# A change to a kernel

A Trainium2 kernel in Tile. Each change is traced through the code before it is run; then its result is given, and at the end why.

## The inputs

From the reference program:

~~~python
D_MODEL = 1024
BATCH = 1
SEQ = 1024
DEPTH = 1
N_ATTN_HEADS = 8
HEAD_DIM = 64
ATTN_WIDTH = N_ATTN_HEADS * HEAD_DIM
N_CONV_GROUPS = 8
CONV_GROUP_DIM = 64
CONV_WIDTH = N_CONV_GROUPS * CONV_GROUP_DIM
CONV_KSIZE = 3
D_FF = 2816
Q_BLOCK = 128
N_SUBLAYERS = 3
N_MOD = 3
EPS = 1e-6
FFN_RES_WEIGHT = 0.5
MIX_IN_WIDTH = 3 * CONV_WIDTH + 3 * ATTN_WIDTH + 2 * D_MODEL
kernel_name = "hybrid_shortconv_stickbreaking_macaron_block"
_drawn_inputs = setup_inputs
def setup_inputs(seed: int = 0) -> dict:
    key = jax.random.key(seed)
    ks = jax.random.split(key, 24)
    f32 = jnp.float32
    L, D = DEPTH, D_MODEL
    def nrm(k, shape, s):
        return jax.random.normal(k, shape, f32) * s
    return {
        "x": nrm(ks[0], (BATCH, SEQ, D), 1.0),
        "c": nrm(ks[1], (BATCH, D), 1.0),
        "w_ada": nrm(ks[2], (L, D, N_SUBLAYERS * N_MOD * D), 0.5 * D ** -0.5),
        "b_ada": nrm(ks[3], (L, N_SUBLAYERS * N_MOD * D), 0.02),
        "norm1_g": 1.0 + nrm(ks[4], (L, D), 0.02),
        "ffn1_w_gu": nrm(ks[5], (L, D, 2 * D_FF), D ** -0.5),
        "ffn1_w_down": nrm(ks[6], (L, D_FF, D), D_FF ** -0.5),
        "norm2_g": 1.0 + nrm(ks[7], (L, D), 0.02),
        "w_mix_in": nrm(ks[8], (L, D, MIX_IN_WIDTH), D ** -0.5),
        "b_merge": nrm(ks[9], (L, 2, D), 0.02),
        "conv_w": nrm(ks[10], (L, CONV_KSIZE, CONV_WIDTH), CONV_KSIZE ** -0.5),
        "w_conv_out": nrm(ks[11], (L, CONV_WIDTH, D), CONV_WIDTH ** -0.5),
        "w_attn_out": nrm(ks[12], (L, ATTN_WIDTH, D), ATTN_WIDTH ** -0.5),
        "w_out": nrm(ks[13], (L, D, D), D ** -0.5),
        "norm3_g": 1.0 + nrm(ks[14], (L, D), 0.02),
        "ffn2_w_gu": nrm(ks[15], (L, D, 2 * D_FF), D ** -0.5),
        "ffn2_w_down": nrm(ks[16], (L, D_FF, D), D_FF ** -0.5),
        "final_g": 1.0 + nrm(ks[17], (D,), 0.02),
    }
def setup_inputs(seed=0):
    import zlib
    import numpy as np
    out = dict(_drawn_inputs(seed))
    spreads = {}
    factors = {'norm1_g': 8.0,
     'norm2_g': 7.217,
     'b_merge': 8.0,
     'norm3_g': 64.0,
     'final_g': 8.093,
     'w_attn_out': 3.04}
    for name, (base, spread) in spreads.items():
        noise = np.random.default_rng([zlib.crc32(name.encode()), seed]).standard_normal(out[name].shape)
        drawn = base * np.exp(spread * noise) if base else spread * noise
        out[name] = __import__('jax').numpy.asarray(drawn.astype(out[name].dtype))
    for name, factor in factors.items():
        out[name] = (out[name] * factor).astype(out[name].dtype)
    return out
~~~

## The kernel

This version passes the check below.

~~~python
from contextlib import ExitStack
import concourse.bass as bass
import concourse.tile as tile
from concourse import mybir
from concourse._compat import with_exitstack
F32 = mybir.dt.float32
F32R = mybir.dt.float32r
AF = mybir.ActivationFunctionType
ALU = mybir.AluOpType
P = 128
T = 1024
D = 1024
KT = D // P
HALF = 512
FF = 2816
NF = FF // P
NH = 8
EPS = 1e-6
NEG = -1.0e30
C_BADA, C_N1, C_N2, C_N3, C_FG, C_BM, C_CW, C_END = 0, 72, 80, 88, 96, 104, 120, 132
BANKS = {"za": 2, "fb": 3, "dn": 2, "st": 1}
PAGES = {"R": 8, "U": 16, "H": 8, "WR": 3, "WS": 11}
GB_PLAN = (2, 0, 1, 0, 1, 0, 2, 2)
LNEXP = "natural_log_exp_and_others"
def hcols(h):
    return slice(h * HALF, (h + 1) * HALF)
@with_exitstack
def block_kernel(
    ctx: ExitStack,
    tc: tile.TileContext,
    xT: bass.AP,
    c_row: bass.AP,
    vecs: bass.AP,
    w_ada: bass.AP,
    w_gu1: bass.AP,
    w_dn1: bass.AP,
    w_mix: bass.AP,
    w_v: bass.AP,
    w_co: bass.AP,
    w_ao: bass.AP,
    w_o: bass.AP,
    w_gu2: bass.AP,
    w_dn2: bass.AP,
    outT: bass.AP,
    stages: int = 9,
):
    nc = tc.nc
    dma = nc.sync.dma_start
    act = nc.scalar.activation
    cp = ctx.enter_context(tc.tile_pool(name="cp", bufs=1))
    big = ctx.enter_context(tc.tile_pool(name="big", bufs=8))
    tp = ctx.enter_context(tc.tile_pool(name="tp", bufs=2))
    ps = ctx.enter_context(tc.tile_pool(name="ps", bufs=1, space=bass.MemoryType.PSUM))
    dram = ctx.enter_context(tc.tile_pool(name="dram", bufs=1, space=bass.MemoryType.DRAM))
    def page(tag, name, dt=F32):
        return big.tile([P, T], dt, tag=tag, bufs=PAGES[tag], name=name)
    def bank(tag, name):
        return ps.tile([P, HALF], F32, tag=tag, bufs=BANKS[tag], name=name)
    def tmp(tag, name, dt=F32):
        return tp.tile([P, HALF], dt, tag=tag, bufs=2, name=name)
    def split(raw, name, tag="WS", lo=nc.vector):
        wh = page(tag, f"{name}h", F32R)
        wl = page(tag, f"{name}l", F32R)
        nc.scalar.copy(out=wh, in_=raw)
        lo.tensor_tensor(out=wl, in0=raw, in1=wh.bitcast(F32), op=ALU.subtract)
        return wh, wl
    def load_split(src, name, tag="WS", lo=nc.vector):
        raw = page("WR", f"{name}r")
        dma(out=raw, in_=src)
        return split(raw, name, tag, lo)
    def put_split(hi, lo, c, src):
        nc.scalar.copy(out=hi[:, c], in_=src)
        nc.vector.tensor_sub(out=lo[:, c], in0=src, in1=hi[:, c].bitcast(F32))
    def prod(out, terms, first=True, last=True):
        n = len(terms)
        for i, (l, r) in enumerate(terms):
            nc.tensor.matmul(out, l, r, start=first and i == 0, stop=last and i == n - 1)
    def term(whl, idx, uhl, cols):
        hi, lo = whl
        uh, ul = uhl
        w = slice(idx * P, (idx + 1) * P)
        return [(hi[:, w], uh[:, cols]), (hi[:, w], ul[:, cols]), (lo[:, w], uh[:, cols])]
    def terms(whl, idx, uhls, cols):
        return [t for kt, uhl in enumerate(uhls) for t in term(whl, idx + kt, uhl, cols)]
    act_last = {}
    def act_table(name, after):
        with tc.issue_after(after):
            return nc.scalar.preload_act_table_set(name).ins
    R = []
    for kt in range(KT):
        r = page("R", f"x{kt}")
        dma(out=r, in_=xT[kt])
        R.append(r)
    cb = page("WS", "cb")
    dma(out=cb, in_=c_row.to_broadcast([P, D]))
    vec = cp.tile([P, C_END], F32, name="vec")
    dma(out=vec, in_=vecs)
    ident = cp.tile([P, P], F32, name="ident")
    nc.gpsimd.memset(ident, 1.0)
    nc.gpsimd.affine_select(out=ident, in_=ident, pattern=[[-1, P]], compare_op=ALU.is_equal,
                            fill=0.0, base=0, channel_multiplier=1)
    onesd = cp.tile([P, P], F32, name="onesd")
    nc.gpsimd.memset(onesd, 1.0 / D)
    epsb = cp.tile([P, 1], F32, name="epsb")
    nc.gpsimd.memset(epsb, EPS)
    act_last["silu"] = act(out=cb, in_=cb, func=AF.Silu).ins
    mods = [cp.tile([P, KT], F32, name=f"mod{m}") for m in range(9)]
    def ada_block(m, nb, tag, queue, on_pool):
        w = page(tag, f"wa{m}_{nb}")
        queue(out=w, in_=w_ada[m * KT + nb])
        acc = mods[m][:, nb:nb + 1]
        if on_pool:
            act_last["pool"] = nc.gpsimd.tensor_tensor(out=w, in0=w, in1=cb, op=ALU.mult).ins
            act(out=w, in_=w, func=AF.Identity, accum_out=acc)
        else:
            nc.vector.scalar_tensor_tensor(out=w, in0=w, scalar=1.0, in1=cb, op0=ALU.mult, op1=ALU.mult,
                                           accum_out=acc)
    def ada_bias(m, c=slice(0, KT)):
        nc.vector.tensor_add(out=mods[m][:, c], in0=mods[m][:, c],
                             in1=vec[:, C_BADA + 8 * m + c.start:C_BADA + 8 * m + c.stop])
    def scale_gain(a, m, gcol, c=slice(0, KT)):
        nc.vector.scalar_tensor_tensor(out=a[:, c], in0=mods[m][:, c], scalar=1.0,
                                       in1=vec[:, gcol + c.start:gcol + c.stop], op0=ALU.add, op1=ALU.mult)
    gain = [cp.tile([P, KT], F32, name=f"gain{s}") for s in range(3)]
    def ada(m):
        for nb in range(KT):
            ada_block(m, nb, "WS", nc.gpsimd.dma_start, nb % 2 == 1)
        ada_bias(m)
        if m % 3 == 1:
            scale_gain(gain[m // 3], m, (C_N1, C_N2, C_N3)[m // 3])
        if m in (2, 8):
            nc.vector.tensor_scalar_mul(out=mods[m], in0=mods[m], scalar1=0.5)
    def ssq(acc, kt, c, nm):
        if kt == 0:
            act(out=acc[:, c], in_=R[kt][:, c], func=AF.Square)
        else:
            s = tmp("sg", f"sq{nm}")
            act(out=s, in_=R[kt][:, c], func=AF.Square)
            nc.vector.tensor_add(out=acc[:, c], in0=acc[:, c], in1=s)
    def rstd(acc, h, nm):
        c = hcols(h)
        v = bank("st", f"nv{nm}")
        prod(v, [(onesd, acc[:, c])])
        y = tmp("ot", f"ny{nm}")
        a = tmp("ah", f"na{nm}")
        if "lnexp" not in act_last or act_last["lnexp"][0] is not act_last["silu"]:
            act_last["lnexp"] = (act_last["silu"], act_table(LNEXP, act_last["silu"]))
        with tc.issue_after(act_last["lnexp"][1]):
            act(out=a, in_=v, func=AF.Ln, bias=epsb, scale=1.0)
            act_last["rstd"] = act(out=y, in_=a, func=AF.Exp, scale=-0.5).ins
        nc.vector.scalar_tensor_tensor(out=a, in0=v, scalar=EPS, in1=y, op0=ALU.add, op1=ALU.mult)
        nc.vector.scalar_tensor_tensor(out=a, in0=a, scalar=-0.5, in1=y, op0=ALU.mult, op1=ALU.mult)
        nc.vector.scalar_tensor_tensor(out=y, in0=a, scalar=1.5, in1=y, op0=ALU.add, op1=ALU.mult)
        return y
    def new_u(nm):
        return [(page("U", f"uh{nm}{kt}", F32R), page("U", f"ul{nm}{kt}", F32R)) for kt in range(KT)]
    def modulate(u, y, h, kt, a, b, nm):
        c = hcols(h)
        t = tmp("hf", f"md{nm}{kt}{h}")
        nc.vector.scalar_tensor_tensor(out=t, in0=R[kt][:, c], scalar=a[:, kt:kt + 1], in1=y,
                                       op0=ALU.mult, op1=ALU.mult)
        hi, lo = u[kt]
        act(out=hi[:, c], in_=t, func=AF.Identity, bias=b[:, kt:kt + 1], scale=1.0)
        nc.vector.scalar_tensor_tensor(out=lo[:, c], in0=t, scalar=b[:, kt:kt + 1],
                                       in1=hi[:, c].bitcast(F32), op0=ALU.add, op1=ALU.subtract)
    class Ffn:
        def __init__(self, u, w_gu, w_dn, gate, nm, tag):
            self.tag = tag
            self.u, self.w_gu, self.w_dn, self.gate, self.nm = u, w_gu, w_dn, gate, nm
            self.hs, self.w = {}, {}
        def load(self, f):
            n = self.nm
            self.w[f] = (load_split(self.w_gu[f], f"{n}g{f}"), load_split(self.w_gu[NF + f], f"{n}u{f}"))
        def glu(self, f, h, bg, bu):
            n = self.nm
            if f not in self.hs:
                self.hs[f] = (page(self.tag, f"{n}hh{f}", F32R), page(self.tag, f"{n}hl{f}", F32R))
            s = tmp("sg", f"{n}sg{f}{h}")
            act_last["silu"] = act(out=s, in_=bg, func=AF.Silu).ins
            t = tmp("hf", f"{n}hf{f}{h}")
            nc.vector.tensor_mul(out=t, in0=s, in1=bu)
            put_split(*self.hs[f], hcols(h), t)
        def gu(self, f, h):
            n = self.nm
            bg = bank("za", f"{n}bg{f}{h}")
            bu = bank("fb", f"{n}bu{f}{h}")
            prod(bg, terms(self.w[f][0], 0, self.u, hcols(h)))
            prod(bu, terms(self.w[f][1], 0, self.u, hcols(h)))
            self.glu(f, h, bg, bu)
        def load_down(self, fs):
            self.wd = [load_split(self.w_dn[f], f"{self.nm}d{f}") for f in fs]
        def down(self, fs, h, tail=None):
            c = hcols(h)
            for dt in range(KT):
                b = bank("dn", f"{self.nm}dn{fs[0]}{dt}{h}")
                prod(b, [t for w, f in zip(self.wd, fs) for t in term(w, dt, self.hs[f], c)])
                nc.vector.scalar_tensor_tensor(out=R[dt][:, c], in0=b, scalar=self.gate[:, dt:dt + 1],
                                               in1=R[dt][:, c], op0=ALU.mult, op1=ALU.add)
                if tail:
                    tail(dt, h)
        def down_wide(self, fs, h, tail):
            c = hcols(h)
            tags = ["dn", "dn", "fb", "fb", "fb", "za", "za"]
            bs = [bank(t, f"{self.nm}dw{dt}") for dt, t in enumerate(tags)]
            for dt, b in enumerate(bs):
                prod(b, term(self.wd[0], dt, self.hs[fs[0]], c), last=False)
            for dt in range(KT):
                t = term(self.wd[1], dt, self.hs[fs[1]], c)
                if dt < len(bs):
                    b = bs[dt]
                    prod(b, t, first=False)
                else:
                    b = bank("dn", f"{self.nm}dw{dt}")
                    prod(b, term(self.wd[0], dt, self.hs[fs[0]], c) + t)
                nc.vector.scalar_tensor_tensor(out=R[dt][:, c], in0=b, scalar=self.gate[:, dt:dt + 1],
                                               in1=R[dt][:, c], op0=ALU.mult, op1=ALU.add)
                tail(dt, h)
        def run(self, start, hooks, done):
            for f in range(start, NF - 1):
                self.load(f)
                for h in range(2):
                    self.gu(f, h)
                for m in hooks.get(f, ()):
                    ada(m)
                if f >= 2 and f % 2 == 0:
                    self.load_down((f - 2, f - 1))
                    for h in range(2):
                        self.down((f - 2, f - 1), h)
            f = NF - 1
            self.load(f)
            acc = page("WS", f"{self.nm}acc")
            def tail(dt, h):
                ssq(acc, dt, hcols(h), f"{self.nm}{dt}{h}")
            for h in range(2):
                self.gu(f, h)
                if h == 0:
                    self.load_down((f - 1, f))
                    self.down((f - 1, f), h, tail)
                else:
                    self.down_wide((f - 1, f), h, tail)
                done(acc, h)
    acc = page("WS", "acc_a")
    for kt in range(KT):
        if kt == 0:
            act(out=acc, in_=R[kt], func=AF.Square)
        else:
            s = page("WS", f"sqa{kt}")
            act(out=s, in_=R[kt], func=AF.Square)
            nc.vector.tensor_add(out=acc, in0=acc, in1=s)
    ys = [rstd(acc, h, f"a{h}") for h in range(2)]
    u1 = new_u("a")
    f1 = Ffn(u1, w_gu1, w_dn1, mods[2], "f", "H")
    b0 = {("g", 0, h): bank("za", f"sg0{h}") for h in range(2)}
    b0.update({("u", 0, h): bank("fb", f"su0{h}") for h in range(2)})
    b0.update({("g", 1, 0): bank("fb", "sg10"), ("g", 1, 1): bank("dn", "sg11")})
    sw = {}
    for kt in range(KT):
        one = slice(kt, kt + 1)
        ada_block(0, kt, "H", dma, True)
        ada_block(1, kt, "H", dma, False)
        if kt < 4:
            k = (("g", 0), ("u", 0), ("g", 1), ("u", 1))[kt]
            sw[k] = load_split(w_gu1[k[1] + (NF if k[0] == "u" else 0)], f"s{k[0]}{k[1]}", lo=nc.gpsimd)
        ada_bias(0, one)
        ada_bias(1, one)
        scale_gain(gain[0], 1, C_N1, one)
        for h in range(2):
            modulate(u1, ys[h], h, kt, gain[0], mods[0], "a")
    for kt in range(KT):
        for (w, f, h), b in b0.items():
            prod(b, term(sw[w, f], kt, u1[kt], hcols(h)), kt == 0, kt == KT - 1)
    for h in range(2):
        f1.glu(0, h, b0["g", 0, h], b0["u", 0, h])
    for h in range(2):
        bu = bank("dn", f"su1{h}")
        prod(bu, terms(sw["u", 1], 0, u1, hcols(h)))
        f1.glu(1, h, b0["g", 1, h], bu)
    with tc.issue_after(act_last["pool"]):
        ada(2)
    def final(acc, h):
        y = rstd(acc, h, f"fin{h}")
        c = hcols(h)
        for kt in range(KT):
            if kt % 2 == 0:
                fo = page("WS", f"fo{kt}{h}")
            t = fo[:, hcols(kt % 2)]
            nc.vector.scalar_tensor_tensor(out=t, in0=R[kt][:, c], scalar=vec[:, C_FG + kt:C_FG + kt + 1],
                                           in1=y, op0=ALU.mult, op1=ALU.mult)
            dma(out=outT[kt, :, c], in_=t)
    u2 = []
    def norm2(acc, h):
        y = rstd(acc, h, f"b{h}")
        if h == 0:
            u2.extend(new_u("b"))
        for kt in range(KT):
            modulate(u2, y, h, kt, gain[1], mods[3], "b")
    f1.run(2, {4: (3,), 6: (4,), 8: (5,), 10: (6,), 12: (7,), 14: (8,)}, final if stages == 1 else norm2)
    if stages == 1:
        return
    res_d = dram.tile([KT, P, T], F32, name="res_d")
    m1_d = dram.tile([KT, P, T], F32, name="m1_d")
    gb_d = dram.tile([KT, P, T], F32, name="gb_d")
    o_d = dram.tile([4, P, T], F32, name="o_d")
    store = nc.gpsimd.dma_start
    for kt in range(KT):
        store(out=res_d[kt], in_=R[kt])
    wv = [load_split(w_v[i], f"wv{i}") for i in range(4)]
    V = []
    for q in range(2):
        js = range(4 * q, 4 * q + 4)
        bs = [bank("za" if j % 4 < 2 else "fb", f"bv{j}") for j in js]
        for kt in range(KT):
            wh, wl = wv[kt // 2]
            wc = hcols(kt % 2)
            uh, ul = u2[kt]
            for j, b in zip(js, bs):
                c = slice(j * P, (j + 1) * P)
                prod(b, [(uh[:, c], wh[:, wc]), (uh[:, c], wl[:, wc]), (ul[:, c], wh[:, wc])],
                     kt == 0, kt == KT - 1)
        for j, b in zip(js, bs):
            v = page("H", f"V{j}", F32R)
            vv = v.rearrange("p (h s d) -> p h s d", h=NH, s=2)
            bb = b.rearrange("p (h d) -> p h d", h=NH)
            nc.scalar.copy(out=vv[:, :, 0, :], in_=bb)
            nc.vector.tensor_sub(out=vv[:, :, 1, :], in0=bb, in1=vv[:, :, 0, :].bitcast(F32))
            V.append(v)
    cv = []
    for ft in range(4):
        wx = load_split(w_mix[8 + ft], f"wx{ft}")
        wc_ = load_split(w_mix[4 + ft], f"wc{ft}")
        wb = load_split(w_mix[ft], f"wb{ft}")
        ch = page("R", f"cvh{ft}", F32R)
        cl = page("R", f"cvl{ft}", F32R)
        vt = page("WS", f"cvv{ft}")
        for h in range(2):
            c = hcols(h)
            o = h * HALF
            bx = bank("za", f"bx{ft}{h}")
            prod(bx, terms(wx, 0, u2, c))
            xs = tmp("sg", f"xs{ft}{h}")
            nc.scalar.copy(out=xs, in_=bx)
            bc = bank("fb", f"bc{ft}{h}")
            prod(bc, terms(wc_, 0, u2, c))
            nc.vector.tensor_mul(out=vt[:, c], in0=xs, in1=bc)
            bb = bank("za", f"bb{ft}{h}")
            prod(bb, terms(wb, 0, u2, c))
            y = tmp("hf", f"cy{ft}{h}")
            for d in range(3):
                w = vec[:, C_CW + 4 * (2 - d) + ft:C_CW + 4 * (2 - d) + ft + 1]
                if d == 0:
                    nc.vector.tensor_scalar_mul(out=y, in0=vt[:, c], scalar1=w)
                else:
                    s = d if h == 0 else 0
                    nc.vector.scalar_tensor_tensor(out=y[:, s:], in0=vt[:, o + s - d:o + HALF - d], scalar=w,
                                                   in1=y[:, s:], op0=ALU.mult, op1=ALU.add)
            nc.vector.tensor_mul(out=y, in0=y, in1=bb)
            put_split(ch, cl, c, y)
        cv.append((ch, cl))
    wco = None
    for n in range(KT):
        wg = load_split(w_mix[24 + n], f"wga{n}")
        if n % 2 == 0:
            wco = load_split(w_co[n // 2], f"wco{n}")
        for h in range(2):
            c = hcols(h)
            b = bank("za", f"bga{n}{h}")
            prod(b, terms(wg, 0, u2, c))
            s = tmp("sg", f"sga{n}{h}")
            act_last["ga"] = act(out=s, in_=b, func=AF.Sigmoid, bias=vec[:, C_BM + n:C_BM + n + 1],
                                 scale=1.0).ins
            b2 = bank("dn", f"bya{n}{h}")
            prod(b2, terms(wco, 4 * (n % 2), cv, c))
            m = tmp("hf", f"m1{n}{h}")
            nc.vector.tensor_mul(out=m, in0=s, in1=b2)
            store(out=m1_d[n, :, c], in_=m)
    lnexp = act_table(LNEXP, act_last["ga"])
    qk = {}
    def qk_fill(p):
        wq = load_split(w_mix[12 + p], f"wq{p}")
        yield
        qr, kr = qk[p] = (page("R", f"qr{p}"), page("R", f"kr{p}"))
        wk = None
        for h in range(2):
            b = bank("fb", f"bq{p}{h}")
            prod(b, terms(wq, 0, u2, hcols(h)))
            nc.scalar.mul(out=qr[:, hcols(h)], in_=b, mul=0.125)
            if h == 0:
                wk = load_split(w_mix[16 + p], f"wk{p}")
            yield
        for h in range(2):
            b = bank("fb", f"bk{p}{h}")
            prod(b, terms(wk, 0, u2, hcols(h)))
            nc.scalar.copy(out=kr[:, hcols(h)], in_=b)
            yield
    def gb_fill(n):
        wg = load_split(w_mix[32 + n], f"wgb{n}")
        yield
        for h in range(2):
            b = bank("fb", f"bgb{n}{h}")
            prod(b, terms(wg, 0, u2, hcols(h)))
            g = tmp("ot", f"gb{n}{h}")
            act(out=g, in_=b, func=AF.Identity, bias=vec[:, C_BM + 8 + n:C_BM + 9 + n], scale=1.0)
            store(out=gb_d[n, :, hcols(h)], in_=g)
            yield
    ops = {}
    def head_ops(hd):
        qr, kr = qk[hd // 2]
        s = slice((hd % 2) * 64, (hd % 2) * 64 + 64)
        q = slice(64 - s.start, 128 - s.start)
        Q, KA, KB = ops[hd] = tuple(page("R", f"{n}{hd}", F32R) for n in ("Q", "KA", "KB"))
        nc.vector.tensor_copy(out=Q[s], in_=qr[s])
        nc.vector.tensor_sub(out=Q[q], in0=qr[s], in1=Q[s].bitcast(F32))
        yield
        nc.vector.tensor_copy(out=KA[s], in_=kr[s])
        nc.vector.tensor_copy(out=KA[q], in_=kr[s])
        yield
        nc.gpsimd.tensor_tensor(out=KB[s], in0=kr[s], in1=KA[s].bitcast(F32), op=ALU.subtract)
        yield
        nc.vector.tensor_sub(out=KB[q], in0=kr[s], in1=KA[s].bitcast(F32))
        yield
    A = {}
    def row(hd, i):
        Q, KA, KB = ops[hd]
        W = P * (i + 1)
        if i < 4:
            if i % 2 == 0:
                A[hd, "p"] = page("WS", f"a{hd}_{i}")
            a0 = A[hd, "p"][:, hcols(i % 2)]
        else:
            a0 = page("WS", f"a{hd}_{i}")
        A[hd, i] = a0
        prev = None
        for n, (k0, k1) in enumerate([(0, W)] if i < 4 else [(HALF, W), (0, HALF)]):
            w = k1 - k0
            nm = f"{hd}_{i}_{n}"
            b = bank("za", f"z{nm}")[:, :w]
            lq = Q[:, i * P:(i + 1) * P]
            prod(b, [(lq, KA[:, k0:k1]), (lq, KB[:, k0:k1])])
            z = a0[:, k0:k1]
            nc.scalar.copy(out=z, in_=b)
            if n == 0:
                nc.gpsimd.affine_select(out=z[:, w - P:], in_=z[:, w - P:], pattern=[[-1, P]],
                                        compare_op=ALU.is_gt, fill=NEG, base=0, channel_multiplier=1)
            l = tmp(("sg", "hf")[n], f"l{nm}")[:, :w]
            act(out=l, in_=z, func=AF.Abs)
            act(out=l, in_=l, func=AF.Exp, scale=-1.0)
            act(out=l, in_=l, func=AF.Ln, bias=1.0, scale=1.0)
            nc.vector.scalar_tensor_tensor(out=l, in0=z, scalar=0.0, in1=l, op0=ALU.max, op1=ALU.add)
            nc.vector.tensor_tensor_scan(
                out=l[:, ::-1], data0=l[:, ::-1], data1=l[:, ::-1],
                initial=0.0 if prev is None else prev[:, 0:1], op0=ALU.add, op1=ALU.bypass)
            nc.gpsimd.tensor_tensor(out=z, in0=z, in1=l, op=ALU.subtract)
            act_last["exp"] = act(out=z, in_=z, func=AF.Exp).ins
            prev = l
    ob = {}
    oh = {}
    def av(hd, hf, j):
        nj = 4 * hf + 4
        if j == 0:
            ob[0] = bank("st", f"o{hd}{hf}")
        o = ob[0]
        i0 = max(4 * hf, j)
        c = slice((i0 - 4 * hf) * P, HALF)
        w = HALF - c.start
        tb = bank("dn", f"t{hd}{hf}{j}")
        for i in range(i0, 4 * hf + 4):
            nc.tensor.transpose(tb[:, (i - 4 * hf) * P:(i - 4 * hf + 1) * P],
                                A[hd, i][:, j * P:(j + 1) * P], ident)
        ah = tmp("ah", f"ah{hd}{hf}{j}", F32R)
        al = tmp("al", f"al{hd}{hf}{j}", F32R)
        nc.vector.tensor_copy(out=ah[:, :w], in_=tb[:, c])
        nc.vector.tensor_sub(out=al[:, :w], in0=tb[:, c], in1=ah[:, :w].bitcast(F32))
        v = V[j][:, hd * P:(hd + 1) * P]
        nc.tensor.matmul(o[:, c], v, ah[:, :w], start=(j == 0), stop=False)
        nc.tensor.matmul(o[:, c], v, al[:, :w], start=False, stop=(j == nj - 1))
        if j == nj - 1:
            s = slice((hd % 2) * 64, (hd % 2) * 64 + 64)
            ot = tmp("ot", f"ot{hd}{hf}")
            nc.scalar.copy(out=ot[s], in_=o[64:128])
            nc.vector.tensor_add(out=ot[s], in0=ot[s], in1=o[0:64])
            if hd < 6:
                store(out=o_d[hd // 2, s, hcols(hf)], in_=ot[s])
            else:
                if 3 not in oh:
                    oh[3] = (page("R", "oh3", F32R), page("R", "ol3", F32R))
                wh, wl = oh[3]
                co = hcols(hf)
                nc.scalar.copy(out=wh[s, co], in_=ot[s])
                nc.vector.tensor_sub(out=wl[s, co], in0=ot[s], in1=wh[s, co].bitcast(F32))
    def chain(*gens):
        for g in gens:
            yield from g
    def step(g):
        return next(g, None)
    for _ in qk_fill(0):
        pass
    for _ in head_ops(0):
        pass
    gbs = iter(range(KT))
    fill = iter(())
    last = None
    with tc.issue_after(lnexp):
        for hd in range(NH):
            even = hd % 2 == 0
            todo = []
            if not even and hd < 7:
                todo.append(qk_fill(hd // 2 + 1))
            for _ in range(GB_PLAN[hd]):
                todo.append(gb_fill(next(gbs)))
            fill = chain(fill, *todo)
            for hf in range(2):
                nxt = iter(())
                if even and hf == 0 or hd == 7:
                    pass
                if hf == 1 and hd < 7:
                    nxt = head_ops(hd + 1)
                for r in range(4):
                    if hf == 1:
                        step(nxt)
                    row(hd, 4 * hf + r)
                    if last:
                        lh, lf = last
                        for j in range(r * (lf + 1), (r + 1) * (lf + 1)):
                            av(lh, lf, j)
                    step(fill)
                last = (hd, hf)
        for j in range(8):
            av(7, 1, j)
        for _ in fill:
            pass
    for p in range(3):
        raw = page("WR", f"or{p}")
        dma(out=raw, in_=o_d[p])
        oh[p] = split(raw, f"o{p}", "R")
    oh = [oh[p] for p in range(4)]
    for kt in range(KT):
        R[kt] = page("H", f"res{kt}")
        dma(out=R[kt], in_=res_d[kt])
    mg = new_u("m")
    wao = None
    for n in range(KT):
        if n % 2 == 0:
            wao = load_split(w_ao[n // 2], f"wao{n}")
        for h in range(2):
            c = hcols(h)
            g = tmp("sg", f"g2{n}{h}")
            dma(out=g, in_=gb_d[n, :, c])
            m = tmp("hf", f"m2{n}{h}")
            dma(out=m, in_=m1_d[n, :, c])
            with tc.issue_after(act_last["exp"]):
                act_last["silu"] = act(out=g, in_=g, func=AF.Sigmoid).ins
            b = bank("fb", f"byb{n}{h}")
            prod(b, terms(wao, 4 * (n % 2), oh, c))
            nc.vector.tensor_mul(out=g, in0=g, in1=b)
            nc.vector.tensor_add(out=m, in0=m, in1=g)
            put_split(*mg[n], c, m)
    acc3 = page("WS", "acc3")
    def out_half(n, h, wo):
        c = hcols(h)
        b = bank("fb", f"bo{n}{h}")
        prod(b, terms(wo, 0, mg, c))
        nc.vector.scalar_tensor_tensor(out=R[n][:, c], in0=b, scalar=mods[5][:, n:n + 1], in1=R[n][:, c],
                                       op0=ALU.mult, op1=ALU.add)
        ssq(acc3, n, c, f"c{n}{h}")
    u3 = []
    def norm3(acc, h):
        y = rstd(acc, h, f"c{h}")
        if h == 0:
            u3.extend(new_u("c"))
        for kt in range(KT):
            modulate(u3, y, h, kt, gain[2], mods[6], "c")
    done = final if stages == 2 else norm3
    for n in range(KT - 3):
        wo = load_split(w_o[n], f"wo{n}")
        for h in range(2):
            out_half(n, h, wo)
    wos = [load_split(w_o[n], f"wo{n}") for n in range(KT - 3, KT)]
    for h in range(2):
        for i in range(3):
            out_half(KT - 3 + i, h, wos[i])
        done(acc3, h)
    if stages == 2:
        return
    Ffn(u3, w_gu2, w_dn2, mods[8], "s", "R").run(0, {}, final)
def layout(inputs):
    import numpy as np
    g = {k: np.asarray(v) for k, v in inputs.items()}
    def cols(v):
        return np.ascontiguousarray(v.reshape(-1, P).T)
    def tiles(w):
        k, n = w.shape
        return np.ascontiguousarray(w.reshape(k // P, P, n // P, P).transpose(2, 1, 0, 3)).reshape(n // P, P, k)
    def half_tiles(w):
        return np.ascontiguousarray(
            w.reshape(4, P, 4, 2, P).transpose(2, 1, 3, 0, 4)).reshape(4, P, 1024)
    vecs = np.concatenate([cols(g["b_ada"][0]), cols(g["norm1_g"][0]), cols(g["norm2_g"][0]),
                           cols(g["norm3_g"][0]), cols(g["final_g"]), cols(g["b_merge"][0]),
                           cols(g["conv_w"][0])], axis=1)
    wm = g["w_mix_in"][0]
    return [
        ("xT", np.ascontiguousarray(g["x"][0].T).reshape(KT, P, T)),
        ("c_row", g["c"]),
        ("vecs", np.ascontiguousarray(vecs)),
        ("w_ada", np.ascontiguousarray(g["w_ada"][0].T).reshape(9 * KT, P, D)),
        ("w_gu1", tiles(g["ffn1_w_gu"][0])),
        ("w_dn1", np.ascontiguousarray(g["ffn1_w_down"][0]).reshape(NF, P, D)),
        ("w_mix", tiles(wm)),
        ("w_v", np.ascontiguousarray(
            wm[:, 2560:3072].reshape(4, 2, P, 512).transpose(0, 2, 1, 3)).reshape(4, P, 1024)),
        ("w_co", half_tiles(g["w_conv_out"][0])),
        ("w_ao", half_tiles(g["w_attn_out"][0])),
        ("w_o", tiles(g["w_out"][0])),
        ("w_gu2", tiles(g["ffn2_w_gu"][0])),
        ("w_dn2", np.ascontiguousarray(g["ffn2_w_down"][0]).reshape(NF, P, D)),
    ]
def kernel(**inputs):
    import numpy as _np
    import concourse.bacc as _bacc
    import concourse.tile as _tile
    from concourse import mybir as _mybir
    from concourse.bass_utils import run_bass_kernel_spmd as _run
    nc = _bacc.Bacc("TRN2", target_bir_lowering=False, num_devices=1)
    arrays, args = {}, []
    for name, a in layout(inputs):
        arrays[f"in_{name}_dram"] = a
        args.append(nc.dram_tensor(f"in_{name}_dram", a.shape, _mybir.dt.from_np(a.dtype), kind="ExternalInput").ap())
    args.append(nc.dram_tensor("out_0_dram", (KT, P, T), F32, kind="ExternalOutput").ap())
    with _tile.TileContext(nc) as tc:
        block_kernel(tc, *args)
    r = _run(nc, [arrays], core_ids=[0])
    got = _np.asarray(r.results[0]["out_0_dram"]).reshape(D, T)
    return _np.ascontiguousarray(got.T).reshape(1, T, D)
~~~

## The check

Each version is built for the chip and then run in the instruction-level simulator with its race detector on. The run must end, and the outputs must be finite and agree with the reference within bounds. A version can fail by a data race, a semaphore race, a deadlock, NaN or inf, wrong values, a read of memory that it has not written, or a refusal by the build. The simulator fills memory that was never written with NaN and refuses most reads of bytes that still belong to an earlier tile. Tile gives a tile its slot at its first write; tiles of one tag take their slots in the order in which the code first writes them, while other ready work may be reordered; a deadlock over slots is found when the kernel is built.

## Change 1, to the kernel above

~~~diff
--- before.py
+++ after.py
@@ -18,9 +18,10 @@
 EPS = 1e-6
 NEG = -1.0e30
 C_BADA, C_N1, C_N2, C_N3, C_FG, C_BM, C_CW, C_END = 0, 72, 80, 88, 96, 104, 120, 132
-BANKS = {"za": 2, "fb": 3, "dn": 2, "st": 1}
+BANKS = {"za": 3, "fb": 2, "dn": 2, "st": 1}
 PAGES = {"R": 8, "U": 16, "H": 8, "WR": 3, "WS": 11}
-GB_PLAN = (2, 0, 1, 0, 1, 0, 2, 2)
+GB_PLAN = (2, 2, 1, 2)
+GROUPS = (((0, 3), (1, 2)), ((4,), (5,), (6,), (7,)))
 LNEXP = "natural_log_exp_and_others"
 def hcols(h):
     return slice(h * HALF, (h + 1) * HALF)
@@ -301,11 +302,11 @@
     m1_d = dram.tile([KT, P, T], F32, name="m1_d")
     gb_d = dram.tile([KT, P, T], F32, name="gb_d")
     o_d = dram.tile([4, P, T], F32, name="o_d")
+    v_d = dram.tile([8, P, T], F32, name="v_d")
     store = nc.gpsimd.dma_start
     for kt in range(KT):
         store(out=res_d[kt], in_=R[kt])
     wv = [load_split(w_v[i], f"wv{i}") for i in range(4)]
-    V = []
     for q in range(2):
         js = range(4 * q, 4 * q + 4)
         bs = [bank("za" if j % 4 < 2 else "fb", f"bv{j}") for j in js]
@@ -323,7 +324,7 @@
             bb = b.rearrange("p (h d) -> p h d", h=NH)
             nc.scalar.copy(out=vv[:, :, 0, :], in_=bb)
             nc.vector.tensor_sub(out=vv[:, :, 1, :], in0=bb, in1=vv[:, :, 0, :].bitcast(F32))
-            V.append(v)
+            store(out=v_d[j], in_=v.bitcast(F32))
     cv = []
     for ft in range(4):
         wx = load_split(w_mix[8 + ft], f"wx{ft}")
@@ -418,40 +419,41 @@
         yield
         nc.vector.tensor_sub(out=KB[q], in0=kr[s], in1=KA[s].bitcast(F32))
         yield
+    V = {}
+    def load_v(hd):
+        V[hd] = page("H", f"V_{hd}", F32R)
+        dma(out=V[hd].bitcast(F32).rearrange("p (j c) -> p j c", j=8),
+            in_=v_d[:, :, hd * P:(hd + 1) * P].rearrange("j p c -> p j c"))
     A = {}
-    def row(hd, i):
+    def rows(hd, idx):
         Q, KA, KB = ops[hd]
-        W = P * (i + 1)
-        if i < 4:
-            if i % 2 == 0:
-                A[hd, "p"] = page("WS", f"a{hd}_{i}")
-            a0 = A[hd, "p"][:, hcols(i % 2)]
-        else:
-            a0 = page("WS", f"a{hd}_{i}")
-        A[hd, i] = a0
-        prev = None
-        for n, (k0, k1) in enumerate([(0, W)] if i < 4 else [(HALF, W), (0, HALF)]):
-            w = k1 - k0
-            nm = f"{hd}_{i}_{n}"
-            b = bank("za", f"z{nm}")[:, :w]
-            lq = Q[:, i * P:(i + 1) * P]
-            prod(b, [(lq, KA[:, k0:k1]), (lq, KB[:, k0:k1])])
-            z = a0[:, k0:k1]
-            nc.scalar.copy(out=z, in_=b)
-            if n == 0:
-                nc.gpsimd.affine_select(out=z[:, w - P:], in_=z[:, w - P:], pattern=[[-1, P]],
-                                        compare_op=ALU.is_gt, fill=NEG, base=0, channel_multiplier=1)
-            l = tmp(("sg", "hf")[n], f"l{nm}")[:, :w]
-            act(out=l, in_=z, func=AF.Abs)
-            act(out=l, in_=l, func=AF.Exp, scale=-1.0)
-            act(out=l, in_=l, func=AF.Ln, bias=1.0, scale=1.0)
-            nc.vector.scalar_tensor_tensor(out=l, in0=z, scalar=0.0, in1=l, op0=ALU.max, op1=ALU.add)
-            nc.vector.tensor_tensor_scan(
-                out=l[:, ::-1], data0=l[:, ::-1], data1=l[:, ::-1],
-                initial=0.0 if prev is None else prev[:, 0:1], op0=ALU.add, op1=ALU.bypass)
-            nc.gpsimd.tensor_tensor(out=z, in0=z, in1=l, op=ALU.subtract)
-            act_last["exp"] = act(out=z, in_=z, func=AF.Exp).ins
-            prev = l
+        a = page("WS" if idx[0] < 4 else "H", f"a{hd}_{idx[0]}")
+        tot = 0
+        for i in idx:
+            W = P * (i + 1)
+            A[hd, i] = (a, tot)
+            for k0 in range(0, W, HALF):
+                w = min(HALF, W - k0)
+                b = bank("za", f"z{hd}_{i}_{k0}")[:, :w]
+                lq = Q[:, i * P:(i + 1) * P]
+                prod(b, [(lq, KA[:, k0:k0 + w]), (lq, KB[:, k0:k0 + w])])
+                nc.scalar.copy(out=a[:, tot + k0:tot + k0 + w], in_=b)
+            tot += W
+            z = a[:, tot - P:tot]
+            nc.gpsimd.affine_select(out=z, in_=z, pattern=[[-1, P]], compare_op=ALU.is_gt,
+                                    fill=NEG, base=0, channel_multiplier=1)
+        a = a[:, :tot]
+        l = page("WS", f"l{hd}_{idx[0]}")[:, :tot]
+        act(out=l, in_=a, func=AF.Abs)
+        act(out=l, in_=l, func=AF.Exp, scale=-1.0)
+        act(out=l, in_=l, func=AF.Ln, bias=1.0, scale=1.0)
+        nc.vector.scalar_tensor_tensor(out=l, in0=a, scalar=0.0, in1=l, op0=ALU.max, op1=ALU.add)
+        for i in idx:
+            o = A[hd, i][1]
+            c = l[:, o:o + P * (i + 1)][:, ::-1]
+            nc.vector.tensor_tensor_scan(out=c, data0=c, data1=c, initial=0.0, op0=ALU.add, op1=ALU.bypass)
+        nc.gpsimd.tensor_tensor(out=a, in0=a, in1=l, op=ALU.subtract)
+        act_last["exp"] = act(out=a, in_=a, func=AF.Exp).ins
     ob = {}
     oh = {}
     def av(hd, hf, j):
@@ -464,13 +466,14 @@
         w = HALF - c.start
         tb = bank("dn", f"t{hd}{hf}{j}")
         for i in range(i0, 4 * hf + 4):
+            a, off = A[hd, i]
             nc.tensor.transpose(tb[:, (i - 4 * hf) * P:(i - 4 * hf + 1) * P],
-                                A[hd, i][:, j * P:(j + 1) * P], ident)
+                                a[:, off + j * P:off + (j + 1) * P], ident)
         ah = tmp("ah", f"ah{hd}{hf}{j}", F32R)
         al = tmp("al", f"al{hd}{hf}{j}", F32R)
         nc.vector.tensor_copy(out=ah[:, :w], in_=tb[:, c])
         nc.vector.tensor_sub(out=al[:, :w], in0=tb[:, c], in1=ah[:, :w].bitcast(F32))
-        v = V[j][:, hd * P:(hd + 1) * P]
+        v = V[hd][:, j * P:(j + 1) * P]
         nc.tensor.matmul(o[:, c], v, ah[:, :w], start=(j == 0), stop=False)
         nc.tensor.matmul(o[:, c], v, al[:, :w], start=False, stop=(j == nj - 1))
         if j == nj - 1:
@@ -492,41 +495,42 @@
             yield from g
     def step(g):
         return next(g, None)
+    load_v(0)
     for _ in qk_fill(0):
         pass
     for _ in head_ops(0):
         pass
-    gbs = iter(range(KT))
-    fill = iter(())
+    gates = chain(*(gb_fill(n) for n in range(KT)))
     last = None
     with tc.issue_after(lnexp):
         for hd in range(NH):
-            even = hd % 2 == 0
-            todo = []
-            if not even and hd < 7:
-                todo.append(qk_fill(hd // 2 + 1))
-            for _ in range(GB_PLAN[hd]):
-                todo.append(gb_fill(next(gbs)))
-            fill = chain(fill, *todo)
+            p, even = divmod(hd, 2)[0], hd % 2 == 0
+            if even:
+                left = 3 * GB_PLAN[p]
+                proj = qk_fill(p + 1) if p < 3 else iter(())
             for hf in range(2):
                 nxt = iter(())
-                if even and hf == 0 or hd == 7:
-                    pass
                 if hf == 1 and hd < 7:
                     nxt = head_ops(hd + 1)
-                for r in range(4):
+                    load_v(hd + 1)
+                for r, idx in enumerate(GROUPS[hf]):
                     if hf == 1:
                         step(nxt)
-                    row(hd, 4 * hf + r)
+                    rows(hd, idx)
                     if last:
                         lh, lf = last
-                        for j in range(r * (lf + 1), (r + 1) * (lf + 1)):
+                        nj = (4, 1)[hf]
+                        for j in range(r * nj, (r + 1) * nj):
                             av(lh, lf, j)
-                    step(fill)
+                    if p < 3 and ((even and hf == 1 and r > 0) or (not even and hf == 0)):
+                        step(proj)
+                    elif left:
+                        left -= 1
+                        step(gates)
                 last = (hd, hf)
         for j in range(8):
             av(7, 1, j)
-        for _ in fill:
+        for _ in gates:
             pass
     for p in range(3):
         raw = page("WR", f"or{p}")
~~~

### Trace

1. The diff, in order:
   - `BANKS`: za 2→3, fb 3→2; dn 2 and st 1 stay, 8 in total.
   - `GB_PLAN` is now per head pair; `GROUPS` is new.
   - New DRAM tile `v_d` [8,128,1024]; each V page (tag H) is stored to it.
   - `load_v(hd)` reads one head's columns into an H page.
   - `row` becomes `rows`: several rows packed in one page (WS or H), with a WS page `l` in place of the sg/hf tmps.
   - `av` reads `A[hd, i]` as (page, offset) and `V[hd]`.
   - The head loop has new stepping of `proj` and `gates`.

2. Suspicion: three fb tiles are open at once in two places, and fb now has 2 slots. At the start, `b0` holds ("u",0,0), ("u",0,1) and ("g",1,0), all in fb. The kt loop opens all six groups at kt=0 and closes them at kt=7.
   - The first matmul of ("g",1,0) waits for a release of u00. That needs u00's eight kt products, g00's eight products and `f1.glu(0, 0, ...)`.
   - Those need u1 pages, za banks, an sg and an hf tmp and an H page pair. None needs g10.
   - Tile holds the blocked first write and lets other ready work go ahead, so the u00 and g00 products run through kt=7, glu reads them, and g10 then takes the bank.
   - WS at that time is cb plus eight `sw` pages, 9 of 11. `ada(2)` uses the rest and does not precede g10's operands.
   - No cycle.

3. Second place: `down_wide` has tags dn, dn, fb, fb, fb, za, za.
   - The tile for dt=4 is the third fb. It waits for dt=2's release: the second-loop `prod(b, t, first=False)` on that bank and the STT into R[2].
   - Those need wd[1] and hs[fs[1]], written by `gu(f, 1)`, whose banks come earlier in every tag's order.
   - The sg tiles of `tail` are first written in dt order, and dt=2's STT does not depend on its own tail. So dt=2 frees fb and dt=4 proceeds.
   - dt=7 takes dn after dt=0 is evacuated. No cycle.
   - Each bank holds one accumulation group, so the delayed order does not clear another group's written-bits.

4. Could fb=2 close a cycle where U pages are waited for? `norm2(acc, 0)` writes 16 new U pages while u1 is still read by the later `gu(f, 1)`, so it waits for matmuls only. Those need one za and one fb bank, freed by earlier `glu` calls.
   - `norm3(acc3, 0)` waits for the three h=1 `out_half` products on mg. With 2 fb banks, bo71 needs bo51's STT into R[5], which uses no hf tmp and no U page.
   - `modulate` may hold both hf slots, but nothing in that path needs hf. It closes.
   - The V phase opens two za and two fb, which fits.

5. Contents of `v_d`. `store(out=v_d[j], in_=v.bitcast(F32))` follows both halves of `vv`, (h s d), so head hd occupies columns hd·128..hd·128+127. `load_v` puts v_d[j,p,hd·128+c] at V[hd][p, j·128+c], and `V[hd][:, j * P:(j + 1) * P]` reads the same 128 columns.
   - For hd=7, j=7 these are DRAM columns 896..1023 and page columns 896..1023.
   - All eight stores precede `load_v(0)` in the code, and the DRAM tile is tracked. Partition is dim 0 on the SBUF side.

6. Is the DMA legal? Both sides are F32 through `bitcast`. The Trainium skill (DMA: Bandwidth & Descriptors) says a cast during DMA needs SWDGE and that a float32r destination always casts. Here the destination is viewed as F32, so the sync queue may carry it. The bytes are already rounded F32R values and return unchanged.
   - Whether the builder objects to an F32R matmul operand last written through an F32 view, the Trainium skill does not say. This stays a residual risk, with no line that makes it a failure.

7. `rows` by hand. Group (0,3): i=0 has W=128, copied to a[:,0:128], select on 0:128. For i=3, tot=128 and W=512, so the copy goes to 128:640 and the select covers 512:640. Group (1,2): 0:256, then 256:640. Rows 4..7 have W=640, 768, 896, 1024, in chunks of 512 and the rest (128, 256, 384, 512). Each chunk fits one bank, and the 1024-wide page is never exceeded.
   - `a[:, :tot]` is fully written before Abs, and `l` before its reads.
   - Masked entries: Abs 1e30, Exp gives 0, Ln(1) gives 0, max(NEG,0) gives 0; the final Exp of NEG gives 0. All finite.
   - The scan runs per row over `l[:, o:o+W][:, ::-1]`, starting at 0. The old two-segment scan with `prev` summed the same keys from the right, so the values agree.

8. `av` schedule. In hf=0 there are 2 groups and `last` is (hd-1,1), nj=4: j=0..7. In hf=1 there are 4 groups and `last` is (hd,0), nj=1: j=0..3. The tail runs `av(7,1,0..7)`. `A` keeps the page itself, because `a = a[:, :tot]` rebinds only afterwards. Offsets: row 3 at 128, row 2 at 256, rows 4..7 at 0. Every block is read at the place it was written.

9. Stepping. `qk_fill` has 5 yields. Even heads at hf=1, r=1..3 give 3 steps; odd heads at hf=0 give 2. All five finish before `head_ops` of the next even head begins at odd hf=1. `head_ops` has 4 yields and 4 steps. Gates get 6, 6, 3 and 6 steps, seven blocks; the loop `for _ in gates` finishes the eighth. For p=0 there are 2+1+4=7 openings for 6 steps, and for p=3 twelve for six. All of gb_d is written before its read.

10. Slots.
   - H: V[hd], V[hd+1] and four `a` pages are 6 of 8, and the eight V{j} pages end with their stores. The `res` pages come after the last av.
   - WS: two `a` pages, one `l`, wq and wk pairs are 7 of 11; cb ended with ada(8).
   - R at hd=0, hf=1: qr0, kr0, Q0, KA0, KB0, Q1, KA1, KB1 are 8. qr1 is first written at r=2, after Q1 has read qr0 for the last time at r=0. kr1 comes at hd=1, after kr0's last read.
   - oh3 and ol3 at hd=6, r=3 take the places of qr3 and kr3, last read by that time.
   - SBUF pools are unchanged in size.

11. Activation tables: Abs, Exp and Ln stay under `issue_after(lnexp)`, and `act_last["exp"]` is the last group's Exp on ACT, so the later Sigmoid still follows it.

12. Weighing: no certain fault. The riskiest accesses are the third open fb bank at the start and in `down_wide`, closed because u00 and dt=2 can finish and be read without it, and the F32-view reload of V, closed by equal dtypes and matching columns. The forecast is a pass, with the builder's view of F32R operands as the main doubt.

Verdict before the run: it passes the check (chance of passing: 77 in 100).

### Result

The version passed the check.

## Why change 1 passed

A near version read memory that it had not written, or went out of bounds:

~~~text
RuntimeError: Attempt to read data for sbuf tensor qr1_7345 (id: 751) accessed memory that's potentially conflicting with
  - qr0_6777 (line 57, id: 684)
~~~

From that version to this one:

~~~diff
--- before.py
+++ after.py
@@ -21,5 +21,5 @@
 BANKS = {"za": 3, "fb": 2, "dn": 2, "st": 1}
 PAGES = {"R": 8, "U": 16, "H": 8, "WR": 3, "WS": 11}
-GB_PLAN = (2, 0, 1, 0, 1, 0, 2, 2)
+GB_PLAN = (2, 2, 1, 2)
 GROUPS = (((0, 3), (1, 2)), ((4,), (5,), (6,), (7,)))
 LNEXP = "natural_log_exp_and_others"
@@ -501,16 +501,12 @@
     for _ in head_ops(0):
         pass
-    gbs = iter(range(KT))
-    fill = iter(())
+    gates = chain(*(gb_fill(n) for n in range(KT)))
     last = None
     with tc.issue_after(lnexp):
         for hd in range(NH):
-            even = hd % 2 == 0
-            todo = []
-            if not even and hd < 7:
-                todo.append(qk_fill(hd // 2 + 1))
-            for _ in range(GB_PLAN[hd]):
-                todo.append(gb_fill(next(gbs)))
-            fill = chain(fill, *todo)
+            p, even = divmod(hd, 2)[0], hd % 2 == 0
+            if even:
+                left = 3 * GB_PLAN[p]
+                proj = qk_fill(p + 1) if p < 3 else iter(())
             for hf in range(2):
                 nxt = iter(())
@@ -527,9 +523,13 @@
                         for j in range(r * nj, (r + 1) * nj):
                             av(lh, lf, j)
-                    step(fill)
+                    if p < 3 and ((even and hf == 1 and r > 0) or (not even and hf == 0)):
+                        step(proj)
+                    elif left:
+                        left -= 1
+                        step(gates)
                 last = (hd, hf)
         for j in range(8):
             av(7, 1, j)
-        for _ in fill:
+        for _ in gates:
             pass
     for p in range(3):
~~~

The easiest place to break is the projection of the next pair. `Q, KA, KB = ops[hd]` is filled by `head_ops`, which reads all 1024 columns of `qr` at its first step, at r=0 of hf=1. `qk_fill` writes them one half per step, by its second and third of five.

In the near version one `step(fill)` follows each group. `GROUPS` gives two groups at hf=0 and four at hf=1, so head 0's six steps go to two gate blocks of three yields. Head 1 then gets two steps at hf=0: the load and the first half of `qr1`. `step(nxt)` at hf=1, r=0 comes before the third, so `nc.vector.tensor_copy(out=Q[s], in_=qr[s])` reads columns 512 to 1023 unwritten. Those bytes still belong to `qr0`, the pair the message names; the reading instruction is likely this copy. The first kernel was protected by four rows at hf=0: four steps wrote both halves of `qr1`, and the fifth finished `kr1` before `KA` read it.

Here `if p < 3 and ((even and hf == 1 and r > 0) or (not even and hf == 0)):` gives `proj` three steps, then two. All five precede `head_ops(2)`. The rule comes from code order and the message: written before read.

The trace in hindsight. The forecast was right. Step 9 decided it: three steps on the even head and two on the odd one finish `qk_fill` before the next even head's `head_ops`. Step 10 adds that `qr1` follows `qr0` in R, the pair of the near message. Step 12 ranked the fb banks and the V reload as riskier and did not name this order. The run settles, for the build and simulator, the doubt in step 6 about the F32-view reload of F32R pages, and the two-bank fb questions of steps 2 to 4. Behaviour on the chip: not run.

To carry over. When a change alters how many loop trips drive a stepped generator, recount its yields against the first read of what it writes; in the near version fewer groups at hf=0 left half of `qr1` unwritten.
